# A change to a kernel

A Trainium2 kernel in Tile. Each change is traced through the code before it is run; then its result is given, and at the end why.

## The inputs

From the reference program:

~~~python
D_MODEL = 2048
BATCH = 1
SEQ = 256
DEPTH = 1
PLE_DIM = 256
BLK = 128
EPS = 1e-6
A_HEAD_DIM = 128
A_WIDTH = D_MODEL // 2
A_HEADS = A_WIDTH // A_HEAD_DIM
A_BRANCHES = ((128, 1), (512, 4), (2048, 16))
B_HEAD_DIM = 64
B_WIDTH = D_MODEL - A_WIDTH
B_HEADS = B_WIDTH // B_HEAD_DIM
B_GROUP = 8
B_KV_HEADS = B_HEADS // B_GROUP
B_WINDOW = 128
MIX_WIDTH = A_WIDTH + B_WIDTH
IN_COLS = 3 * A_WIDTH + B_WIDTH + 2 * B_KV_HEADS * B_HEAD_DIM
N_GROUPS = 4
EXPERTS_PER_GROUP = 8
N_EXPERTS = N_GROUPS * EXPERTS_PER_GROUP
TOP_K = 2
D_EXPERT = D_MODEL // 8
DEPTH_2 = 2
N_REC = (DEPTH_2 + 1) // 2
N_ATT = DEPTH_2 // 2
RG_WIDTH = 2048
RG_HEADS = 8
RG_BLOCK = RG_WIDTH // RG_HEADS
CONV_WIDTH = 4
RG_C = 8.0
HG_HEADS = 16
HG_DK = 128
HG_DV = 128
HG_QK = HG_HEADS * HG_DK
HG_WIDTH = HG_HEADS * HG_DV
HG_CHUNK = 64
REC_IN = 2 * RG_WIDTH + 2 * HG_QK + 2 * HG_WIDTH
REC_OUT = RG_WIDTH + HG_WIDTH
ATT_HEADS = 8
ATT_DH = 128
ATT_QK = ATT_HEADS * 2 * ATT_DH
ATT_BLOCK = 128
def setup_inputs(seed=0):
    out = dict(first_inputs(seed))
    for name, value in second_inputs(seed + 1).items():
        if name != "x":
            out[name + "_2"] = value
    return out
def setup_inputs(seed=0):
    import zlib
    import numpy as np
    out = dict(_drawn_inputs(seed))
    spreads = {}
    factors = {'g_ple': 8.0,
     'b_grp': 4.508,
     'b_exp': 3.9,
     'rec_norm_2': 7.664,
     'rg_conv_b_2': 3.224,
     'rg_b_gate_a_2': 8.0,
     'rg_b_gate_x_2': 8.0,
     'hg_out_norm_2': 8.0,
     'att_norm_2': 8.0,
     'att_q_norm_2': 8.0,
     'att_k_norm_2': 8.0,
     'att_sub_norm_2': 8.0}
    for name, (base, spread) in spreads.items():
        noise = np.random.default_rng([zlib.crc32(name.encode()), seed]).standard_normal(out[name].shape)
        drawn = base * np.exp(spread * noise) if base else spread * noise
        out[name] = __import__('jax').numpy.asarray(drawn.astype(out[name].dtype))
    for name, factor in factors.items():
        out[name] = (out[name] * factor).astype(out[name].dtype)
    return out
~~~

## The kernel

This version passes the check below. Parts that the changes do not touch are left out, as marked.

~~~python
import math
from collections import deque
import concourse.bass as bass
import concourse.tile as tile
import numpy as np
from concourse import mybir
from concourse._compat import with_exitstack
F32 = mybir.dt.float32
F32R = mybir.dt.float32r
I32 = mybir.dt.int32
AF = mybir.ActivationFunctionType
OP = mybir.AluOpType
AX = mybir.AxisListType
PSUM = bass.MemoryType.PSUM
D = 2048
T = 256
KD = D // 128
RAW = 4
LEAD = 3
WAIT = 2
BUDGET = (1.5, 1.7)
EPS = 1e-6
# ... lines 23 to 35 left out
class Background:
    def __init__(self, meters):
        self.live = deque()
        self.meters = meters
        self.credit = [0.0 for _ in meters]
        self.width = 2
    def add(self, gen):
        self.live.append(gen)
    def turn(self, budget, width=None):
# ... lines 45 to 47 left out
        while self.live and ran < (width or self.width) and min(self.credit) > 0:
            gen = self.live.popleft()
            more = 1
            while more and more != WAIT and min(self.credit) > 0:
# ... lines 52 to 62 left out
            ran += more != WAIT
        self.live.extendleft(reversed(stay))
    def drain(self, until=None):
        while self.live and not (until and until()):
            self.turn((10.0, 10.0))
class Products:
    def __init__(self, nc, raw, wbuf, psum, bg):
        self.nc, self.raw, self.wbuf, self.psum, self.bg = nc, raw, wbuf, psum, bg
        self.units, self.loads = [], []
        self.tiles, self.split = {}, {}
# ... lines 73 to 75 left out
    def block(self, tiles, parts, n, lhs, on_done, width=None, ahead=None):
        blk = {"n": n, "lhs": lhs, "on_done": on_done, "acc": None}
        base = len(self.loads)
        self.loads += tiles
        for i, chunks in enumerate(parts):
            self.units.append({"blk": blk, "load": base + i // 2, "half": i % 2, "chunks": chunks,
                               "first": i == 0, "last": i == len(parts) - 1, "width": width, "ahead": ahead})
    def joint(self, tiles, parts):
        base = len(self.loads)
        self.loads += tiles
        for i, (blk, chunks, first, last, width) in enumerate(parts):
            self.units.append({"blk": blk, "load": base + i // 2, "half": i % 2, "chunks": chunks,
                               "first": first, "last": last, "width": width, "ahead": None})
    def load(self, upto):
        while self.n_load < min(upto, len(self.loads)):
            t = self.raw.tile([128, 2048], F32, tag="raw", name="raw")
            self.nc.sync.dma_start(out=t, in_=self.loads[self.n_load])
            self.tiles[self.n_load] = t
            self.n_load += 1
    def prep(self, upto):
        nc = self.nc
        while self.n_prep < min(upto, len(self.units)):
            u = self.units[self.n_prep]
            self.load(u["load"] + 1)
            src = self.tiles[u["load"]][:, u["half"] * 1024:(u["half"] + 1) * 1024]
            hi = self.wbuf.tile([128, 1024], F32R, tag="wh", name="wh")
            lo = self.wbuf.tile([128, 1024], F32R, tag="wl", name="wl")
            nc.scalar.copy(hi, src)
            nc.vector.tensor_tensor(lo, src, hi.bitcast(F32), op=OP.subtract)
            self.split[self.n_prep] = (hi, lo)
            if u["ahead"]:
                for c in u["chunks"]:
                    u["ahead"](c)
            self.n_prep += 1
            if u["half"] or self.n_prep == len(self.units) or self.units[self.n_prep]["load"] != u["load"]:
                self.tiles.pop(u["load"])
                self.load(u["load"] + 1 + RAW)
            if self.n_prep == len(self.units) and self.on_prepared:
                self.on_prepared()
    def run(self, count=None):
        nc = self.nc
        end = len(self.units) if count is None else min(len(self.units), self.done + count)
        self.load(RAW)
        while self.done < end:
            u = self.units[self.done]
            self.flush()
            self.prep(self.done + LEAD + 1)
# ... lines 123 to 125 left out
            if u["first"]:
                blk["acc"] = [self.psum.tile([128, 512], F32, tag="mm", name="mm") for _ in range(2)]
            for tt in range(2):
                acc = blk["acc"][tt][:, :n]
                t = slice(tt * 128, tt * 128 + 128)
                for i, c in enumerate(u["chunks"]):
# ... lines 132 to 135 left out
                    nc.tensor.matmul(acc, xh[:, t], wh, start=st, stop=False)
                    nc.tensor.matmul(acc, xh[:, t], wl, start=False, stop=False)
                    nc.tensor.matmul(acc, xl[:, t], wh, start=False, stop=sp)
            if u["last"]:
                self.pending.append(lambda b=blk: b["on_done"](b["acc"]))
            self.done += 1
            self.bg.turn(u["width"] or BUDGET)
# ... lines 143 to 146 left out
class Kernel:
    def __init__(self, tc, ctx, ap, out):
        self.tc, self.nc, self.ctx, self.ap, self.out = tc, tc.nc, ctx, ap, out
        nc = self.nc
        self.keep = ctx.enter_context(tc.tile_pool(name="keep", bufs=1))
        self.raw = ctx.enter_context(tc.tile_pool(name="raws", bufs=RAW))
        self.wbuf = ctx.enter_context(tc.tile_pool(name="wbuf", bufs=4))
        self.act = ctx.enter_context(tc.tile_pool(name="acts", bufs=9))
        self.psum = ctx.enter_context(tc.tile_pool(name="psum", bufs=4, space=PSUM))
# ... lines 156 to 158 left out
        self.bg = Background([self.v, self.s])
        self.newton = 0
    def bank(self, tag="bg"):
        return self.psum.tile([128, 512], F32, tag=tag, name=tag)
    def a8(self, shape, dt):
        return self.act.tile(shape, dt, tag="act", name="act")
    def rsqrt(self, pool, total, n, scale, eps, name):
        v = self.v
        x = pool.tile([128, n], F32, tag="nx", name="nx")
        t = pool.tile([128, n], I32, tag="nt", name="nt")
        y = pool.tile([128, n], I32, tag=name, name=name)
        w = pool.tile([128, n], F32, tag="nw", name="nw")
        v.tensor_scalar(x, total, scale, eps, op0=OP.mult, op1=OP.add)
        v.tensor_scalar(t, x.bitcast(I32), 1, None, op0=OP.logical_shift_right)
        v.tensor_scalar(y, t, -1.0, MAGIC, op0=OP.mult, op1=OP.add)
        yf = y.bitcast(F32)
        for _ in range(3):
            v.tensor_tensor(w, yf, yf, op=OP.mult)
            v.scalar_tensor_tensor(w, w, -0.5, x, op0=OP.mult, op1=OP.mult)
            v.scalar_tensor_tensor(yf, w, 1.5, yf, op0=OP.add, op1=OP.mult)
        return yf
# ... lines 180 to 188 left out
        hi, lo = dst[:, 0, i], dst[:, 1, i]
        if scale is None:
            self.v.tensor_tensor(lo, src, hi.bitcast(F32), op=OP.subtract)
        else:
            self.v.scalar_tensor_tensor(lo, src, scale, hi.bitcast(F32), op0=OP.mult, op1=OP.subtract)
    def first(self, prod):
        nc, tc, ap, bg = self.nc, self.tc, self.ap, self.bg
        v, s, pe = self.v, self.s, nc.tensor
        keep = self.keep
        self.ident = keep.tile([128, 128], F32, name="ident")
        self.pf = keep.tile([128, ap["pf"].shape[1]], F32, name="pf")
        self.h = keep.tile([128, 2, D], F32, name="h")
        tp = self.tmp = tc.tile_pool(name="tmp1", bufs=2)
        tp = tp.__enter__()
        self.tp = tp
        cst = tp.tile([128, 3, 384], F32, name="cst", bufs=1)
        xraw = [self.a8([128, 8, T], F32) for _ in range(2)]
        self.xt = [self.a8([128, 2, 4, T], F32R) for _ in range(4)]
        sink = tp.tile([128, 16], F32, name="sink", bufs=1)
# ... lines 208 to 222 stand in the diff
                ready.add(g)
# ... lines 224 to 239 stand in the diff
        left = {"b0": 4, "b1": 4, "a0": 4, "a1": 4}
        st = {}
        def evac(name, acc):
            t = tp.tile([128, 2, 512], F32, tag=name, name=name)
            for tt in range(2):
                s.mul(t[:, tt], acc[tt], rstd[:, tt:tt + 1])
            return t
        def kv_done(acc):
            kd = tp.tile([128, 2, 2, 2, 64], F32, name="kd", bufs=1)
            vb = st["vb"] = tp.tile([128, 2, 128], F32, name="vb", bufs=1)
            for tt in range(2):
                for g in range(2):
                    s.mul(kd[:, tt, g], acc[tt][:, None, g * 64:g * 64 + 64].to_broadcast([128, 2, 64]),
                          rstd[:, tt:tt + 1])
                s.mul(vb[:, tt], acc[tt][:, 128:256], rstd[:, tt:tt + 1])
            def gen():
                ps = self.bank()
                for g in range(2):
                    for tt in range(2):
                        pe.transpose(ps[:, g * 256 + tt * 128:g * 256 + tt * 128 + 128],
                                     kd[:, tt, g].rearrange("p a b -> p (a b)"), self.ident)
                yield
                kt = st["kt"] = tp.tile([128, 2, 256], F32, name="kt", bufs=1)
                v.tensor_copy(kt.rearrange("p g t -> p (g t)"), ps)
            bg.add(gen())
# ... lines 265 to 270 stand in the diff
            yield
# ... lines 272 to 279 stand in the diff
                p = slice(64 * e, 64 * e + 64)
                b = self.bank()
                pe.matmul(b[:, 0:128], qt[p, 0:128], kt[p, g, 0:128], start=True, stop=True)
                pe.matmul(b[:, 128:384], qt[p, 128:256], kt[p, g], start=True, stop=True)
                sc.append(b)
            yield
            S = tp.tile([128, 2, 384], F32, tag="S2", name="S2", bufs=3)
            m3 = tp.tile([128, 2, 3], F32, tag="m3", name="m3", bufs=3)
            m = tp.tile([128, 2, 2], F32, tag="m", name="m", bufs=3)
            es = tp.tile([128, 2, 2], F32, tag="es", name="es", bufs=3)
            den = tp.tile([128, 2, 2], F32, tag="den", name="den", bufs=3)
            for e in range(2):
                hd = 2 * j + e
                v.scalar_tensor_tensor(S[:, e], dmb, -(2.0 ** (-8.0 * (hd + 1) / 16)), sc[e][:, :384],
                                       op0=OP.mult, op1=OP.add)
            v.tensor_reduce(m3, S.rearrange("p e (a b) -> p e a b", b=128), axis=AX.X, op=OP.max)
            sk = sink[:, 2 * j:2 * j + 2]
            v.tensor_tensor(m3[:, :, 2], m3[:, :, 1], m3[:, :, 2], op=OP.max)
            v.tensor_tensor(m, m3[:, :, 0:3:2], sk[:, :, None].to_broadcast([128, 2, 2]), op=OP.max)
            v.tensor_tensor(es, sk[:, :, None].to_broadcast([128, 2, 2]), m, op=OP.subtract)
            v.tensor_scalar(m, m, -1.0, None, op0=OP.mult)
            yield
            for e in range(2):
                s.activation(S[:, e, 0:128], S[:, e, 0:128], AF.Exp, bias=m[:, e, 0:1], accum_out=den[:, e, 0:1])
                s.activation(S[:, e, 128:384], S[:, e, 128:384], AF.Exp, bias=m[:, e, 1:2],
                             accum_out=den[:, e, 1:2])
# ... lines 306 to 314 left out
            for e in range(2):
                b = self.bank()
                for i in range(3):
                    pe.transpose(b[:, i * 128:i * 128 + 128], S[:, e, i * 128:i * 128 + 128], self.ident)
# ... lines 319 to 337 left out
        def a_head(q, k, vkey, i, hd, key):
            c0 = i * 128
            ps = self.bank()
            for tt in range(2):
                pe.transpose(ps[:, tt * 128:tt * 128 + 128], q[:, tt, c0:c0 + 128], self.ident)
                pe.transpose(ps[:, 256 + tt * 128:256 + tt * 128 + 128], k[:, tt, c0:c0 + 128], self.ident)
            yield
            qt = tp.tile([128, 256], F32, tag="qt", name="qt", bufs=3)
            kt = tp.tile([128, 256], F32, tag="kta", name="kta", bufs=3)
            s.mul(qt, ps[:, :256], 128.0 ** -0.5)
            v.tensor_copy(kt, ps[:, 256:])
            yield
            b = self.bank()
            pe.matmul(b[:, 0:128], qt[:, 0:128], kt[:, 0:128], start=True, stop=True)
            pe.matmul(b[:, 128:384], qt[:, 128:256], kt, start=True, stop=True)
# ... lines 353 to 356 left out
            v.tensor_reduce(m3, S.rearrange("p (a b) -> p a b", b=128), axis=AX.X, op=OP.max, negate=True)
            v.tensor_tensor(m3[:, 1:2], m3[:, 1:2], m3[:, 2:3], op=OP.min)
            yield
            s.activation(S[:, 0:128], S[:, 0:128], AF.Exp, bias=m3[:, 0:1])
            s.activation(S[:, 128:384], S[:, 128:384], AF.Exp, bias=m3[:, 1:2])
            yield
            den = tp.tile([128, 2], F32, tag="den", name="dena", bufs=3)
            v.scalar_tensor_tensor(S[:, 0:128], S[:, 0:128], 1.0, cma[:, 0:128], op0=OP.mult, op1=OP.mult,
                                   accum_out=den[:, 0:1])
            v.scalar_tensor_tensor(S[:, 128:384], S[:, 128:384], 1.0, cma[:, 128:384], op0=OP.mult, op1=OP.mult,
                                   accum_out=den[:, 1:2])
            v.reciprocal(den, den)
            v.tensor_scalar(S[:, 0:128], S[:, 0:128], den[:, 0:1], None, op0=OP.mult)
            v.tensor_scalar(S[:, 128:384], S[:, 128:384], den[:, 1:2], None, op0=OP.mult)
            yield
            b = self.bank()
            for t in range(3):
                pe.transpose(b[:, t * 128:t * 128 + 128], S[:, t * 128:t * 128 + 128], self.ident)
            yield
            P = S
# ... lines 377 to 383 stand in the diff
            pe.matmul(b[:, 0:128], val[:, 0, w], P[:, 0:128], start=True, stop=True)
            pe.matmul(b[:, 128:256], val[:, 0, w], P[:, 128:256], start=True, stop=False)
            pe.matmul(b[:, 128:256], val[:, 1, w], P[:, 256:384], start=False, stop=True)
            yield
            self.high(mx[hd // 4], hd % 4, b[:, :256])
            yield
            self.low(mx[hd // 4], hd % 4, b[:, :256])
            left[key] -= 1
        def qb_done(n):
            def f(acc):
                q = evac("aq", acc)
                for j in range(4):
                    bg.add(b_pair(q, n * 4 + j, f"b{n}"))
            return f
        def a_done(n, what):
            def f(acc):
                st[what, n] = evac("a" + what, acc)
                if what == "k":
                    for i in range(4):
                        bg.add(a_head(st["q", n], st["k", n], ("v", n), i, n * 4 + i, f"a{n}"))
            return f
        def mlhs(c):
            g = c // 4
            key = ("a0", "a1", "b0", "b1")[g]
# ... lines 408 to 415 stand in the diff
        def b_part(n):
            def f(acc):
                for tt in range(2):
                    o = self.h[:, tt, n * 512:n * 512 + 512]
                    v.tensor_tensor(o, acc[tt], o, op=OP.add)
            return f
        for n in range(4):
            prod.block([wout[n * 4 + i] for i in (2, 3)], two[4:], 512, mlhs, b_part(n))
        n_before = len(prod.units)
        for n in range(4):
            prod.block([wout[n * 4 + i] for i in (0, 1)], two[:4], 512, mlhs, self.h_done(n))
        return n_before
    def h_done(self, n):
        return lambda acc: self.h_block(n, acc)
N_EXP = 32
SLOTS = 64
PAIRS = N_EXP // 2
P_MOE, P_PLE, P_FIN, P_REC, P_ATT = 16, 32, 48, 64, 80
class Second(Kernel):
    def h_block(self, n, acc):
        nc, tc, ap, bg = self.nc, self.tc, self.ap, self.bg
        v, s, pe = self.v, self.s, nc.tensor
        if n == 0:
            bg.width = 2
# ... lines 440 to 450 left out
            praw = self.a8([128, 2, T], F32)
            self.pt = self.a8([128, 2, 2, T], F32R)
# ... lines 453 to 459 left out
            self.hnh = [self.a8([128, D], F32R) for _ in range(2)]
            self.hnl = [self.a8([128, D], F32R) for _ in range(2)]
        if n == 1:
            bg.add(self.pgen())
        tp = self.tp
        blk = slice(n * 512, n * 512 + 512)
        for tt in range(2):
            o = self.h[:, tt, blk]
            v.tensor_tensor(o, acc[tt], o, op=OP.add)
            junk = tp.tile([128, 512], F32, tag="junk", name="junk", bufs=1)
            s.activation(junk, o, AF.Square, accum_out=self.ssp[:, tt, n:n + 1])
# ... lines 471 to 476 left out
        def gen():
            hT = self.a8([128, 4, T], F32)
            banks = []
            for tt in range(2):
                b = self.bank()
                for i in range(4):
                    pe.transpose(b[:, i * 128:i * 128 + 128],
                                 self.h[:, tt, n * 512 + i * 128:n * 512 + i * 128 + 128], self.ident)
                banks.append(b)
            yield
            g = self.pf[:, P_MOE + 4 * n:P_MOE + 4 * n + 4]
# ... lines 488 to 498 left out
        bg.add(gen())
        if n < 3:
            bg.add(split())
        else:
            self.last_split = split
    def ple_first(self, prod):
        self.pph = [None, None]
        def done(n):
            def f(acc):
                if n % 2 == 0:
                    self.pph[n // 2] = self.a8([128, 2, 1024], F32)
                for tt in range(2):
                    self.s.mul(self.pph[n // 2][:, tt, n % 2 * 512:n % 2 * 512 + 512], acc[tt], 0.5)
            return f
        prod.on_prepared = lambda: self.moe_load(8)
        parts = []
        for n in range(4):
            blk = {"n": 512, "lhs": lambda c: (self.pt[:, 0, c], self.pt[:, 1, c]), "on_done": done(n), "acc": None}
            parts.append((blk, [0, 1], True, True, None))
        prod.joint([self.ap["w_ple"][0], self.ap["w_ple"][1]], parts)
    def moe_load(self, upto):
        upto = min(upto, PAIRS * 12)
        while self.moe_at < upto:
            k = self.moe_at
            if k % 8 < 4:
                t = self.raw.tile([128, D], F32, tag="raw", name="raw")
            else:
                t = self.tp.tile([128, D], F32, tag="rawm", name="rawm", bufs=4)
# ... lines 527 to 529 left out
    def route(self):
        nc, tp = self.nc, self.tp
# ... lines 532 to 536 left out
        before, ones = cm[:, 72:200], cm[:, 200:328]
        ss = t([2], "ss2")
        v.tensor_reduce(ss, self.ssp, axis=AX.X, op=OP.add)
        rstd = self.rsqrt(tp, ss, 2, 1.0 / D, EPS, "rstd")
        lg = t([2, 36], "lg")
        for tt in range(2):
            v.scalar_tensor_tensor(lg[:, tt], self.rbank[:, tt * 64:tt * 64 + 36], rstd[:, tt:tt + 1], self.rb,
# ... lines 544 to 576 left out
        pe.matmul(b[:, 32:64], ones, sel[:, 0], start=True, stop=False)
        pe.matmul(b[:, 32:64], before, sel[:, 1], start=False, stop=True)
        pe.matmul(b[:, 64:96], ones, sel[:, 0], start=True, stop=False)
        pe.matmul(b[:, 64:96], ones, sel[:, 1], start=False, stop=True)
        v.tensor_tensor(d2, m2, m1, op=OP.subtract)
        s.activation(d2, d2, AF.Exp)
        v.scalar_tensor_tensor(self.rk1.rearrange("p t e -> p (t e)"), b[:, 0:64], 1.0,
                               sel.rearrange("p t e -> p (t e)"), op0=OP.add, op1=OP.mult)
        yield
        v.tensor_reduce(gw, ge, axis=AX.X, op=OP.add)
        v.scalar_tensor_tensor(w1, d2, 1.0, gw, op0=OP.add, op1=OP.mult)
        v.reciprocal(w1, w1)
        v.tensor_tensor(d2, d2, w1, op=OP.mult)
        v.tensor_tensor(e1, e1, w1[:, :, None].to_broadcast([128, 2, 8]), op=OP.mult)
        v.tensor_tensor(e2, e2, d2[:, :, None].to_broadcast([128, 2, 8]), op=OP.mult)
        v.tensor_tensor(cb8, e1, e2, op=OP.add)
        v.tensor_tensor(self.comb[:, :, 0:32].rearrange("p t (g e) -> p t g e", e=8), gox,
                        cb8[:, :, None, :].to_broadcast([128, 2, 4, 8]), op=OP.mult)
        v.tensor_copy(self.comb[:, :, 32], rstd)
        most = t([1], "most")
# ... lines 597 to 604 stand in the diff
        v, s, pe = self.v, self.s, nc.tensor
        oh = tp.tile([128, 2, 2, SLOTS], F32, tag="oh", name="oh", bufs=2)
        ohr = tp.tile([128, 2, 2, SLOTS], F32R, tag="ohr" + tag, name="ohr", bufs=bufs)
        oht = tp.tile([128, T], F32R, tag="oht" + tag, name="oht", bufs=bufs)
        cw = tp.tile([128, 2], F32, tag="cw" + tag, name="cw", bufs=bufs)
        v.tensor_tensor(oh, iota[:, None, None, :].to_broadcast([128, 2, 2, SLOTS]),
                        rk1[:, :, :, None].to_broadcast([128, 2, 2, SLOTS]), op=OP.is_equal)
        s.copy(ohr.rearrange("p a b c -> p (a b c)"), oh.rearrange("p a b c -> p (a b c)"))
        yield ohr, oht, cw
        b = self.bank()
        for tt in range(2):
            pe.transpose(b[:, tt * 128:tt * 128 + 128], oh[:, tt].rearrange("p a b -> p (a b)"), self.ident)
        for tt in range(2):
            pe.matmul(b[:, 256:258], oh[:, tt].rearrange("p a b -> p (a b)"), comb[:, tt],
                      start=tt == 0, stop=tt == 1)
        for tt in range(2):
            pe.matmul(b[:, 258:259], oh[:, tt].rearrange("p a b -> p (a b)"), self.comb[:, tt, 32:33],
                      start=tt == 0, stop=tt == 1)
        v.tensor_scalar(cw[:, 1:2], b[:, 258:259], 0.5, None, op0=OP.mult)
        for e in range(2):
# ... lines 625 to 629 left out
    def gather(self, ohr, xg, q):
# ... lines 631 to 637 left out
        g = self.pf[:, P_MOE + 4 * q:P_MOE + 4 * q + 4]
# ... lines 639 to 642 left out
        for tt in range(2):
# ... lines 644 to 649 left out
    def expert_pair(self, w_in, w_out, done, xg, oht, cw, between, added):
        nc, tp = self.nc, self.tp
# ... lines 652 to 668 left out
        for k in range(2):
            pe.transpose(b[:, k * 128:k * 128 + 128], hid[:, k * 128:k * 128 + 128], self.ident)
# ... lines 671 to 688 left out
                added(n - 2)
            late = (oht, yh, yl, n)
        return late
    def experts(self, done_all, added):
        late = None
        sets, xgs, gens = {}, {}, {}
        def choose(p, part):
            if p < PAIRS:
                if part == 0:
                    gens[p] = self.slots(self.rk1[:, :, 2 * p:2 * p + 2], self.comb[:, :, 2 * p:2 * p + 2], self.iota1)
                    sets[p] = next(gens[p])
                else:
                    next(gens.pop(p))
        def take(p, q):
            if p < PAIRS:
                if q == 0:
                    xgs[p] = self.a8([128, KD, 128], F32)
                self.gather(sets[p][0], xgs[p], q)
        routing = self.route()
# ... lines 708 to 722 stand in the diff
                if 0 < i < 5:
                    take(p + 1, i - 1)
                if i == 4:
                    choose(p + 2, 0)
                if i == 5:
                    choose(p + 2, 1)
            def done(k, p=p):
                self.moe_load(12 * p + k + 8)
                if p == PAIRS - 1:
                    done_all(k)
            if p == PAIRS - 1:
                if late:
                    self.scatter(*late)
                    late = None
                self.more_than_slots()
            _, oht, cw = sets[p]
            def w_in(e, q, i, p=p):
                return self.moe_tiles[12 * p + 2 * q + e][:, i * 512:i * 512 + 512]
            def w_out(e, n, k, p=p):
# ... lines 742 to 746 left out
    def more_than_slots(self):
        nc, tc, tp = self.nc, self.tc, self.tp
        most = nc.values_load(self.most[0:1, 0:1], min_val=0, max_val=T)
        with tc.If(most > SLOTS):
            with tc.For_i(0, PAIRS, 1) as i:
# ... lines 752 to 755 left out
                xg = self.a8([128, KD, 128], F32)
                for _ in range(1, T // SLOTS):
# ... lines 758 to 764 left out
                    def half(tile_at, e, k):
                        if (tile_at, e, k) not in held:
                            t = self.wbuf.tile([128, 1024], F32, tag="wl" if e else "wh", name="whalf")
                            src = self.ap["w_moe"][bass.ds(i * 12 + tile_at + e, 1)].rearrange("a p n -> (a p) n")
                            self.nc.sync.dma_start(out=t, in_=src[:, k * 1024:k * 1024 + 1024])
                            held[tile_at, e, k] = t
                        return held[tile_at, e, k]
# ... lines 772 to 780 left out
class Third(Second):
    def squares(self, n, sums, junk):
        for tt in range(2):
            self.s.activation(junk, self.h[:, tt, n * 512:n * 512 + 512], AF.Square,
                              accum_out=sums[:, tt, n:n + 1])
    def turn_block(self, n, col, dst, wait=1):
        pe = self.nc.tensor
        for _ in range(wait):
            yield
        banks = []
        for half in range(2):
            b = self.bank()
            for i in range(2):
                for tt in range(2):
                    c = (4 * n + 2 * half + i) * 128
                    pe.transpose(b[:, i * 256 + tt * 128:i * 256 + tt * 128 + 128], self.h[:, tt, c:c + 128],
                                 self.ident)
            banks.append(b)
        yield
        x = self.a8([128, 2, 4, T], F32R)
        for f in (self.high, self.low):
            for i in range(4):
                c = col + 4 * n + i
                f(x, i, banks[i // 2][:, i % 2 * 256:i % 2 * 256 + 256], self.pf[:, c:c + 1])
        dst[n] = x
    def operand(self, groups):
        def lhs(c):
            if groups[c // 4] is None:
                self.bg.drain(lambda: groups[c // 4] is not None)
# ... lines 810 to 820 left out
        self.st = {}
    def ple_blocks(self, prod):
        ap = self.ap
        for n in range(4):
            prod.block([ap["w_ple_gate"][4 * n + i] for i in range(4)], TWO, 512, self.operand(self.xn),
                       lambda acc, n=n: self.ple_done(n, acc))
    def gf_load(self):
        self.gf = self.a8([128, D], F32)
        self.nc.sync.dma_start(out=self.gf, in_=self.ap["g_final"].to_broadcast([128, D]))
    def open_late(self):
        self.tmp = self.tc.tile_pool(name="tmp3", bufs=2)
        self.tp = self.tmp.__enter__()
    def tm(self):
        return self.tp.tile([128, 2, 512], F32, tag="tm", name="tm", bufs=5)
    def ple_done(self, n, acc):
        v, s = self.v, self.s
        if n == 0:
            r = self.rsqrt(self.tp, self.total(self.ss_n, "tot_n"), 2, 1.0 / D, EPS, "rstd")
            self.half_r = self.tp.tile([128, 2], F32, name="half_r", bufs=1)
            v.tensor_scalar(self.half_r, r, 0.5, None, op0=OP.mult)
        th, junk = self.tm(), self.tm()
        blk = slice(n * 512, n * 512 + 512)
        for tt in range(2):
            s.activation(th[:, tt], acc[tt], AF.Tanh, scale=self.half_r[:, tt:tt + 1])
        for tt in range(2):
# ... lines 846 to 850 left out
            s.activation(junk[:, 0], th[:, tt], AF.Square, accum_out=self.ss_h[:, tt, n:n + 1])
            s.activation(junk[:, 1], o, AF.Square, accum_out=self.ss_z[:, tt, n:n + 1])
        self.bg.add(self.turn_block(n, P_REC, self.x2))
        if n == 3:
            self.bg.add(self.rec_start())
    def rec_start(self):
        v, s, tp, keep, st = self.v, self.s, self.tp, self.keep, self.st
        while self.x2[3] is None:
            yield WAIT
        yield
        rf = self.rsqrt(tp, self.total(self.ss_h, "tot_h"), 2, 1.0 / D, EPS, "rf")
# ... lines 862 to 865 left out
        r2 = self.rsqrt(tp, tz, 2, 1.0 / D, EPS, "r2")
# ... lines 867 to 872 left out
        for tt in range(2):
# ... lines 874 to 877 left out
    def rg_parameters(self):
        v, s, tp = self.v, self.s, self.tp
# ... lines 880 to 882 left out
        v.tensor_scalar(self.hb, self.pf[:, BA:BA + 32], 0.5, None, op0=OP.mult)
        lam = self.pf[:, LAM:LAM + 16]
# ... lines 885 to 902 left out
        v.tensor_scalar(self.hgc, self.pf[:, HGN:HGN + 1], 0.25 * 128.0 ** -0.5, None, op0=OP.mult)
        self.one = tp.tile([128, 1], F32, name="one", bufs=1)
        v.memset(self.one, 1.0)
    def rec_blocks(self, prod):
        ap, st, bg = self.ap, self.st, self.bg
        lhs = self.operand(self.x2)
        def done(kind, i):
            def f(acc):
                if "rs" not in st:
                    bg.drain(lambda: "rs" in st)
                if (kind, i) == ("x", 0):
# ... lines 914 to 916 left out
                    self.ya = [self.a8([128, 8, T], F32) for _ in range(2)]
                    bg.add(self.rg_all())
                t = self.tm()
                for tt in range(2):
                    self.s.mul(t[:, tt], acc[tt], st["rs"][:, tt:tt + 1])
                st[kind, i] = t
                if (kind, i) == ("fq", 0):
                    bg.add(self.hg_all())
            return f
        at = 0
        for i in range(4):
            for kind in ("x", "g"):
                prod.block([ap["rec_in"][at + k] for k in range(4)], TWO, 512, lhs, done(kind, i))
                at += 4
        for i in range(8):
            for kind in ("fq", "ig"):
                prod.block([ap["rec_in"][at + k] for k in range(4)], TWO, 512, lhs, done(kind, i))
                at += 4
        self.yg = [None] * 8
        for part in range(2):
            for n in range(4):
                chunks = [[c + 16 * part for c in u] for u in TWO]
                prod.block([ap["rec_out"][8 * n + 4 * part + k] for k in range(4)], chunks, 512, self.y_lhs,
                           lambda acc, p=part, n=n: self.rec_done(p, n, acc), ahead=self.y_lhs)
    def y_lhs(self, c):
        g = c // 4
        if self.yg[g] is None:
            if g >= 4:
                key = ("yb", (g - 4) * 2 + 1)
                if key not in self.st:
                    self.bg.drain(lambda: key in self.st)
            src = (self.ya if g < 4 else self.yb)[g % 4 // 2][:, g % 2 * 4:g % 2 * 4 + 4]
            x = self.yg[g] = self.a8([128, 2, 4, T], F32R)
# ... lines 950 to 953 left out
    def rec_done(self, part, n, acc):
        for tt in range(2):
            o = self.h[:, tt, n * 512:n * 512 + 512]
            self.v.tensor_tensor(o, acc[tt], o, op=OP.add)
        if part:
# ... lines 959 to 963 left out
            self.bg.add(self.turn_block(n, P_ATT, self.x3))
            if n == 3:
                self.bg.add(self.att_start())
# ... lines 967 to 969 left out
    def rg_all(self):
        v, s, pe, st, rp, pf = self.v, self.s, self.nc.tensor, self.st, self.rp, self.pf
        def t(tag):
            return rp.tile([128, 4, T], F32, tag=tag, name=tag)
        def turned(x, half):
            b = self.bank()
            for i in range(2):
                for tt in range(2):
                    c = (2 * half + i) * 128
                    pe.transpose(b[:, i * 256 + tt * 128:i * 256 + tt * 128 + 128], x[:, tt, c:c + 128], self.ident)
            return b
        for j in range(4):
            while ("x", j) not in st:
                yield WAIT
# ... lines 984 to 986 left out
            def conv(half, b, lagged):
                for i in range(2):
# ... lines 989 to 991 left out
                    if not lagged:
                        s.activation(xc[:, k], src, AF.Identity, scale=pf[:, CW + 48 + f:CW + 49 + f],
                                     bias=pf[:, CB + f:CB + f + 1])
                        continue
                    for tap in (2, 1, 0):
                        lag = 3 - tap
                        w = CW + 16 * tap + f
                        v.scalar_tensor_tensor(xc[:, k, lag:], src[:, :T - lag], pf[:, w:w + 1], xc[:, k, lag:],
                                               op0=OP.mult, op1=OP.add)
            def gates(hh):
                banks = [self.bank() for _ in range(2)]
# ... lines 1003 to 1021 left out
            def two(hh):
                return slice(2 * hh, 2 * hh + 2)
            def gated(hh):
                c = two(hh)
                v.scalar_tensor_tensor(ti[:, c], ti[:, c], 1.0, xc[:, c], op0=OP.add, op1=OP.mult)
            def newton(hh):
                c = two(hh)
# ... lines 1029 to 1032 left out
            def gate_out(half, b, tanh):
                c = two(half)
# ... lines 1035 to 1072 left out
            while ("g", j) not in st:
                yield WAIT
# ... lines 1075 to 1098 left out
        self.yb = [self.a8([128, 8, T], F32) for _ in range(2)]
        st["rg"] = True
    def hg_all(self):
        while "rg" not in self.st:
            yield WAIT
        for gi in range(8):
            while ("fq", gi) not in self.st:
                yield WAIT
            yield from self.hg_front(gi)
    def hg_front(self, gi):
        v, s, pe, st, hp = self.v, self.s, self.nc.tensor, self.st, self.hp
# ... lines 1110 to 1129 left out
        for h in range(2):
            for tt in range(2):
                c = slice(h * 128, h * 128 + 128)
                pe.matmul(bb[:, quad(h, tt)], lf[:, tt, c], upto, start=True, stop=True)
                pe.transpose(bq[:, quad(h, tt)], q[:, tt, c], self.ident)
        yield
        bt, qt, kt = t("bt", [512]), t("qt", [512]), t("kt", [512])
# ... lines 1137 to 1139 left out
        for h in range(2):
            for tt in range(2):
                pe.transpose(bk[:, quad(h, tt)], f[:, tt, h * 128:h * 128 + 128], self.ident)
# ... lines 1143 to 1167 left out
        def weigh(w):
            if w == 1:
                xs[w] = t("th", [512])
                v.scalar_tensor_tensor(xs[w], kt, 1.0, qt, op0=OP.subtract, op1=OP.mult, reverse0=True)
                return
            xl, xr = halves(xs[w], w)
            v.tensor_tensor(xl, xl, halves(kt, w)[0], op=OP.mult)
# ... lines 1175 to 1188 left out
        def square(bank, at, w):
            x = xs.pop(w)
            small(bank, at, x if w > 1 else kt, x)
        spans(64)
        s.copy(kt, bk)
# ... lines 1194 to 1242 left out
        small(bc, 0, kt, qt)
# ... lines 1244 to 1252 left out
        while ("ig", gi) not in st:
            yield WAIT
        self.bg.add(self.hg_back(gi, pm, px, st.pop(("ig", gi))))
        yield
    def hg_back(self, gi, pm, px, ig):
# ... lines 1258 to 1272 left out
        for k in range(4):
            s.activation(y[:, 0, 0:128], bo[:, k * 128:k * 128 + 128], AF.Square, accum_out=ms[:, k:k + 1])
        yield
        r = self.rsqrt(hp, ms, 4, 0.25 / 128 / 128, EPS, "ro")
# ... lines 1277 to 1283 left out
        for h in range(2):
            for tt in range(2):
                pe.transpose(b[:, h * 256 + tt * 128:h * 256 + tt * 128 + 128], y[:, tt, h * 128:h * 128 + 128],
                             self.ident)
        yield
        at = gi % 4 * 2
# ... lines 1290 to 1294 left out
        tp = self.tp = self.tmp.__enter__()
# ... lines 1296 to 1303 left out
    def att_start(self):
        v, s, tp, keep, st = self.v, self.s, self.tp, self.keep, self.st
        while self.x3[3] is None:
            yield WAIT
        yield
        st["rx"] = self.rsqrt(tp, self.total(self.ss_x, "tot_x"), 2, 1.0 / D, EPS, "rx")
        yield
        e = tp.tile([128, 2], F32, name="lam_e")
        for i in range(2):
            v.scalar_tensor_tensor(self.lp[:, 2 * i], self.lp[:, 2 * i], 1.0, self.lp[:, 2 * i + 1],
                                   op0=OP.mult, op1=OP.mult, accum_out=e[:, i:i + 1])
# ... lines 1315 to 1320 left out
        v.tensor_copy(self.gain, self.pf[:, QN:QN + 2])
# ... lines 1322 to 1330 left out
        v.tensor_scalar(self.subc, self.pf[:, SUBN:SUBN + 2], 0.5 * (1.0 - LAM_INIT), None, op0=OP.mult)
        yield
    def att_blocks(self, prod):
        ap, st, bg = self.ap, self.st, self.bg
# ... lines 1335 to 1337 left out
        def done(kind, i):
            def f(acc):
                if "rx" not in st:
                    bg.drain(lambda: "rx" in st)
                t = self.tm()
                for tt in range(2):
                    self.s.mul(t[:, tt], acc[tt], st["rx"][:, tt:tt + 1])
                st[kind, i] = t
                if (kind, i) == ("q", 0):
                    bg.add(self.att_all())
            return f
        at = 0
        for i in range(4):
            for kind in ("q", "k", "v", "u"):
                prod.block([ap["att_in"][at + k] for k in range(4)], TWO, 512, lhs, done(kind, i))
                at += 4
        for n in range(4):
            prod.block([ap["att_out"][4 * n + k] for k in range(4)], TWO, 512, self.operand(self.ay),
                       lambda acc, n=n: self.att_done(n, acc))
    def att_done(self, n, acc):
        blk = slice(n * 512, n * 512 + 512)
        for tt in range(2):
            o = self.h[:, tt, blk]
            self.v.tensor_tensor(o, acc[tt], o, op=OP.add)
            self.nc.sync.dma_start(out=self.out[0, tt * 128:tt * 128 + 128, blk], in_=o)
    def att_all(self):
        for gi in range(4):
            while ("k", gi) not in self.st:
                yield WAIT
            yield from self.att_group(gi)
    def att_group(self, gi):
        v, s, pe, st, tp = self.v, self.s, self.nc.tensor, self.st, self.tp
# ... lines 1370 to 1373 left out
        for i, x in enumerate(qk):
            sq = t("sq", [8, 128])
            s.activation(sq.rearrange("p a b -> p (a b)"), x.rearrange("p a b -> p (a b)"), AF.Square)
# ... lines 1377 to 1379 left out
        r = self.rsqrt(tp, ms.rearrange("p a b -> p (a b)"), 16, 1.0 / 128, EPS, "rqk")
# ... lines 1381 to 1396 left out
        for i, x in enumerate(qk):
            banks = []
            for half in range(2):
                b = self.bank()
                for k in range(2):
                    for tt in range(2):
                        c = (2 * half + k) * 128
                        pe.transpose(b[:, k * 256 + tt * 128:k * 256 + tt * 128 + 128], x[:, tt, c:c + 128],
                                     self.ident)
# ... lines 1406 to 1415 left out
        self.bg.add(heads[0])
        self.bg.add(heads[1])
        while self.heads_done < 2 * gi + 2:
            yield WAIT
# ... lines 1420 to 1422 left out
        for k in range(4):
            s.activation(sq[:, 0:256], o[:, k // 2, k % 2 * 256:k % 2 * 256 + 256], AF.Square,
                         accum_out=m4[:, k:k + 1])
        yield
        r = self.rsqrt(tp, m4, 4, 1.0 / 256, 1e-5, "ro")
        while ("u", gi) not in st:
            yield WAIT
        u = st.pop(("u", gi))
        tu = t("sq", [2, 512])
        for tt in range(2):
            s.activation(tu[:, tt], u[:, tt], AF.Tanh, scale=0.5)
        yield
        for tt in range(2):
# ... lines 1436 to 1442 left out
        for half in range(2):
            b = self.bank()
            for k in range(2):
                for tt in range(2):
                    c = (2 * half + k) * 128
                    pe.transpose(b[:, k * 256 + tt * 128:k * 256 + tt * 128 + 128], o[:, tt, c:c + 128], self.ident)
            banks.append(b)
        yield
        x = self.a8([128, 2, 4, T], F32R)
# ... lines 1452 to 1457 left out
    def att_head(self, gi, h, qt, kt, rc, o):
        v, s, pe, st, tp = self.v, self.s, self.nc.tensor, self.st, self.tp
# ... lines 1460 to 1462 left out
        for i in range(2):
            b = self.bank()
            sh = 2 * h + i
            pe.matmul(b[:, 0:128], qt[:, sh, 0:128], kt[:, sh, 0:128], start=True, stop=True)
            pe.matmul(b[:, 128:384], qt[:, sh, 128:256], kt[:, sh], start=True, stop=True)
# ... lines 1468 to 1479 left out
        for i in range(2):
            for tt, c in enumerate(parts):
                s.activation(S[:, i, c], S[:, i, c], AF.Exp, scale=rc[:, tt, 2 * h + i:2 * h + i + 1],
                             bias=m[:, i, tt:tt + 1], accum_out=den[:, i, tt:tt + 1])
# ... lines 1484 to 1486 left out
        for tt, c in enumerate(parts):
# ... lines 1488 to 1490 left out
        for k in range(3):
            pe.transpose(b[:, k * 128:k * 128 + 128], S[:, 0, k * 128:k * 128 + 128], self.ident)
# ... lines 1493 to 1496 left out
        while ("v", gi) not in st:
            yield WAIT
# ... lines 1499 to 1504 left out
        for tt in range(2):
            s.mul(o[:, tt, h * 256:h * 256 + 256], b[:, tt * 256:tt * 256 + 256], w[:, 0, tt:tt + 1])
        self.heads_done += 1
    def experts_and_gate(self, prod):
        def done_all(k):
            if k == 8:
                prod.load(4)
                self.gf_load()
        def added(n):
            self.squares(n, self.ss_n, self.tp.tile([128, 512], F32, tag="junk", name="junk", bufs=1))
            for _ in self.turn_block(n, P_PLE, self.xn):
                pass
        late = self.experts(done_all, added)
        prod.prep(LEAD)
        self.scatter(*late)
        added(2)
        self.squares(3, self.ss_n, self.tp.tile([128, 512], F32, tag="junk", name="junk", bufs=1))
        self.bg.add(self.turn_block(3, P_PLE, self.xn))
        self.tmp.__exit__(None, None, None)
        self.open_late()
    def whole(self):
        prod = Products(self.nc, self.raw, self.wbuf, self.psum, self.bg)
        self.first(prod)
        self.late_setup()
        self.ple_first(prod)
        prod.run()
        prod.flush()
        self.bg.drain()
        prod = Products(self.nc, self.raw, self.wbuf, self.psum, self.bg)
        self.ple_blocks(prod)
        self.rec_blocks(prod)
        self.att_blocks(prod)
        self.experts_and_gate(prod)
        prod.run()
        prod.flush()
# ... lines 1540 to 1546 left out
def _constants():
# ... lines 1548 to 1570 left out
    return {"cst_mix": np.stack(mix, 1), "ident": np.eye(128, dtype=np.float32), "cst_moe": moe,
            "cst_rec": np.stack(rec, 1).astype(np.float32), "cst_att": np.concatenate(att, 1).astype(np.float32)}
def _layout(a):
    o = _constants()
    x = a["x"][0]
    o["xT"] = x.T.reshape(16, 128, 256).transpose(1, 0, 2)
    o["x"] = x.reshape(2, 128, 2048).transpose(1, 0, 2)
    o["pf"] = _columns([a[n] for n in (
# ... lines 1579 to 1614 left out
def kernel(**inputs):
# ... lines 1616 to 1622 left out
    out = nc.dram_tensor("out_0_dram", (1, T, D), F32, kind="ExternalOutput").ap()
# ... lines 1624 to 1627 left out
~~~

## The check

Each version is built for the chip and then run in the instruction-level simulator with its race detector on. The run must end, and the outputs must be finite and agree with the reference within bounds. A version can fail by a data race, a semaphore race, a deadlock, NaN or inf, wrong values, a read of memory that it has not written, or a refusal by the build. The simulator fills memory that was never written with NaN and refuses most reads of bytes that still belong to an earlier tile. Tile gives a tile its slot at its first write; tiles of one tag take their slots in the order in which the code first writes them, while other ready work may be reordered; a deadlock over slots is found when the kernel is built. The race detector takes semaphore waits and drains, with what follows from them, as order. Queue order serves between TensorE's matmuls and transposes, except in the row-tile case below; on another engine it does not order a compute instruction's write after an earlier compute instruction's read, whatever the distance. It also counts as data races, when nothing orders them, two engines on one PSUM bank and 32-partition quadrant, reads included; two matmuls from different row tiles of one tiling mode into one bank and quadrant; and two Pool instructions in which different Q7 cores both read or both write the same 16 partitions, the cores being counted from each operand's start partition. A wait on an engine's compute instruction covers its earlier compute instructions. Most reads of SBUF or PSUM bytes last written under another tensor's name are refused, padding included.

## Change 1, to the kernel above

~~~diff
--- before.py
+++ after.py
@@ -208,15 +208,6 @@
         win = ap["w_in"]
         two = [[2 * i, 2 * i + 1] for i in range(8)]
         four = [list(range(4 * i, 4 * i + 4)) for i in range(4)]
-        prod.block([win[0], win[1]], four, 256, lambda c: xlhs(c), lambda acc: kv_done(acc))
-        nc.sync.dma_start(out=self.pf, in_=ap["pf"])
-        for g in range(4):
-            nc.sync.dma_start(out=xraw[g // 2][:, (g % 2) * 4:(g % 2) * 4 + 4], in_=ap["xT"][:, g * 4:g * 4 + 4])
-            if g % 2 == 0:
-                prod.load(g // 2 + 1)
-        nc.sync.dma_start(out=self.h, in_=ap["x"])
-        nc.sync.dma_start(out=self.ident, in_=ap["ident"])
-        ready = set()
         def xlhs(c):
             g = c // 4
             if g not in ready:
@@ -224,16 +215,29 @@
                 for i in range(4 * g, 4 * g + 4):
                     self.hilo(self.xt[g], i % 4, xraw[g // 2][:, i % 8], self.pf[:, i:i + 1])
             return self.xt[g][:, 0, c % 4], self.xt[g][:, 1, c % 4]
+        ready = set()
+        prod.block([win[2 + i] for i in range(4)], two, 512, xlhs, lambda acc: qb_done(0)(acc), ahead=xlhs)
+        prod.block([win[0], win[1]], four, 256, xlhs, lambda acc: kv_done(acc))
+        nc.sync.dma_start(out=self.pf, in_=ap["pf"])
         for g in range(4):
-            prod.prep(g + 1)
-            xlhs(4 * g)
+            nc.sync.dma_start(out=xraw[g // 2][:, (g % 2) * 4:(g % 2) * 4 + 4], in_=ap["xT"][:, g * 4:g * 4 + 4])
+            prod.load(g + 1)
+            if g == 2:
+                nc.sync.dma_start(out=self.h, in_=ap["x"])
+        nc.sync.dma_start(out=self.ident, in_=ap["ident"])
         nc.sync.dma_start(out=cst, in_=ap["cst_mix"])
         nc.sync.dma_start(out=sink, in_=ap["sinks"].to_broadcast([128, 16]))
-        ss = tp.tile([128, 2], F32, name="ss", bufs=1)
-        junk = self.a8([128, D], F32)
-        for tt in range(2):
-            s.activation(junk, self.h[:, tt], AF.Square, accum_out=ss[:, tt:tt + 1])
-        rstd = self.rsqrt(tp, ss, 2, 1.0 / D, EPS, "rstd")
+        rstd = tp.tile([128, 2], F32, name="rstd_x", bufs=1)
+        def stats():
+            for _ in range(4):
+                yield
+            ss = tp.tile([128, 2], F32, name="ss", bufs=1)
+            junk = self.a8([128, D], F32)
+            for tt in range(2):
+                s.activation(junk, self.h[:, tt], AF.Square, accum_out=ss[:, tt:tt + 1])
+                yield
+            v.tensor_copy(rstd, self.rsqrt(tp, ss, 2, 1.0 / D, EPS, "rstd"))
+        bg.add(stats())
         dma, cma, dmb = cst[:, 0], cst[:, 1], cst[:, 2]
         mx = [self.a8([128, 2, 4, T], F32R) for _ in range(4)]
         bg.width = 3
@@ -265,6 +269,8 @@
         def b_pair(q, j, key):
             g = j // 4
             c0 = (j % 4) * 128
+            while "kt" not in st:
+                yield WAIT
             ps = self.bank()
             for tt in range(2):
                 pe.transpose(ps[:, tt * 128:tt * 128 + 128], q[:, tt, c0:c0 + 128], self.ident)
@@ -272,8 +278,6 @@
             qt = tp.tile([128, 256], F32, tag="qt", name="qt", bufs=3)
             s.mul(qt, ps[:, :256], 64.0 ** -0.5)
             yield
-            while "kt" not in st:
-                yield WAIT
             kt = st["kt"]
             sc = []
             for e in range(2):
@@ -377,7 +381,7 @@
             s.copy(P, b[:, :384])
             yield
             while vkey not in st:
-                yield WAIT
+                yield
             val = st[vkey]
             b = self.bank()
             w = slice(c0, c0 + 128)
@@ -408,8 +412,8 @@
             if left[key]:
                 bg.drain(lambda: not left[key])
             return mx[g][:, 0, c % 4], mx[g][:, 1, c % 4]
-        tile_at = 2
-        for f in [qb_done(0), qb_done(1)] + [a_done(n, w) for n in range(2) for w in "qkv"]:
+        tile_at = 6
+        for f in [qb_done(1)] + [a_done(n, w) for n in range(2) for w in "qkv"]:
             prod.block([win[tile_at + i] for i in range(4)], two, 512, xlhs, f)
             tile_at += 4
         wout = ap["w_out"]
@@ -597,8 +601,6 @@
         self.most = tp.tile([128, 1], I32, name="mosti", bufs=1)
         v.tensor_reduce(most, b[:, 64:96], axis=AX.X, op=OP.max)
         v.tensor_copy(self.most, most)
-        for _ in self.last_split():
-            pass
         yield
     def slots(self, rk1, comb, iota, tag="", bufs=3):
         nc, tp = self.nc, self.tp
@@ -708,15 +710,18 @@
         next(routing)
         choose(0, 0)
         take(0, 0)
+        take(0, 1)
+        for _ in self.last_split():
+            pass
+        take(0, 2)
         next(routing)
+        take(0, 3)
         choose(1, 0)
-        choose(0, 1)
-        choose(1, 1)
         for p in range(PAIRS):
             def between(i, p=p):
                 nonlocal late
-                if p == 0 and i < 3:
-                    take(0, i + 1)
+                if p == 0 and i in (1, 2):
+                    choose(i - 1, 1)
                 if i == 0 and late:
                     self.scatter(*late)
                     late = None
~~~

### Trace

1. Hunks in order.
 - First hunk: moves block order. `prod.block([win[2 + i] for i in range(4)], two, 512, xlhs, ..., ahead=xlhs)` now precedes the kv block (`win[0], win[1]`). Eager `prep`/`xlhs` calls go; `prod.load(g + 1)` fills tag "raw". `rstd` becomes tile `rstd_x`, written by a background generator `stats()`; `junk` (tag "act") and `ss` move into it.
 - `b_pair`: the wait on "kt" moves before the first bank.
 - `a_head`: `yield WAIT` on `vkey` becomes a plain `yield`.
 - Block list: `tile_at = 6`, one `qb_done` fewer.
 - `route`: drops `last_split`.
 - `experts`: takes 0 to 3 of pair 0 are spread around `last_split` and the second `next(routing)`; `choose(0, 1)` and `choose(1, 1)` move to `between` 1 and 2.

2. Indices. The old order used win 0-1 (kv), 2-5 (q0), 6-9 (q1). The new one uses 2-5, 0-1, then `tile_at = 6`, so q1 still gets 6-9 and the rest follow. `two` has 8 parts and 4 loads (`base + i // 2`); `four` has 4 parts and 2 loads. Every weight meets its own handler. Handlers named before their definition sit in lambdas called only from `run`, after `first` returns.

3. Raw slots. The loop calls `load(1)` to `load(4)`: four tiles in `RAW = 4` slots. `run` calls `self.load(RAW)`, which adds nothing. Load 4 comes only from `prep` after unit 1 has read tile 0 (`self.load(0 + 1 + RAW)`). No raw tile is wanted before its predecessor's reads are written. Closes.

4. Operands `xt`. Unit 0 runs `prep(4)`: units 0-3 have chunks 0-7, and `ahead` writes `xt[0]` and `xt[1]`. Unit 1 runs `prep(5)`, chunks 8-9, `xt[2]`. Unit 3 runs `prep(7)`, chunks 12-13, `xt[3]`. Each is written before `lhs` reads it, since `run` also goes through `xlhs`. The `pf` and `xraw` DMAs are issued in `first`, earlier in the code. Closes.

5. Is `rstd` written before `evac` reads it? `evac` for q0 runs from `pending` at the next `flush`, at the start of unit 8. By then `turn` has been called after units 0 to 7, eight times. `stats` needs seven resumptions: four bare yields, two squares, one finish with `v.tensor_copy(rstd, ...)`. It is the only live generator. Each turn adds about 1.5 and 1.7 of credit and goes on if `min(self.credit) > 0`. A 2048-element square is 186 + 0.833 x 2048 = 1892 ns by the Trainium skill's ScalarE page. If unused credit is forgotten, the scalar credit runs 1.7 to -0.2, then 1.5 to -0.4, then 1.3: still positive on the seventh turn, with one turn spare. If one turn takes several bare yields, it is only earlier. Lines 45-47 and 52-62 are left out, so the exact charge is not visible, but both readings put the write before unit 8. The producer `self.h` has its DMA already issued.

6. "act" slots, nine. `xraw` 2, `xt` 4, `junk` 1 make 7. `xraw` ends its reads at unit 3's `prep`, and `junk` after the two squares (its last access). The four `mx` tiles are first written at the ends of heads, later: 4 + 4 = 8 live. Had `stats` run on turn 1, `junk` would precede `xt[2]`, still 7. Closes.

7. `rsqrt(..., "rstd")` still uses tag "rstd"; its result is copied at once to `rstd_x` on VectorE, F32 to F32 in SBUF, legal. Tile orders the copy.

8. b_pair. q0 arrives at unit 8, kv at unit 12, so pairs 0-3 wait. Can the kv generator be starved behind them? A WAIT is not counted (`ran += more != WAIT`), so `turn` reaches it. No bank or "qt" slot is held during the wait, because the loop is now before `self.bank()`. With 3 "qt" slots and 4 waiting pairs, a wait after the copy would have held all three; the move removes that.

9. Does tag "aq" (2 slots) deadlock? Tiles: q0 at 8, q1 at 20, branch q at 28, branch q at 52. The third tile needs all first steps of pairs 0-3 written before unit 28. Pairs start around turn 13-14, three abreast. The visible vector work of a pair is about two 384-element ops, one 768-element reduce and small ops, a few microseconds. Fourteen turns give 21 units of vector credit, plus whatever was saved. The fourth pair needs one earlier pair to finish, about 10 steps, so about turn 24. Lines 306-337 are partly left out, so the margin is a few turns, but nothing shown breaks it. At 52, pairs 4-7 have had many more turns.

10. a_head. Heads wait on `vkey` after writing P in S. With a plain `yield`, three waiting heads fill `width` 3 and the fourth does not start, so a fourth tile from a three-slot tag such as "S2" is not asked for. Can `drain` spin for ever? `mlhs` is reached only in the wout blocks; the last v block has its `pending` entry flushed at the start of the first wout unit, before `lhs`. `vkey` is set, so the waiters advance. Older pairs stand in front in the queue. Closes.

11. Routing. The first `next(routing)` stops after `rk1`; the visible yields are that one and the final one. `take(0, q)` uses `ohr` (from `choose(0, 0)`) and quarter q of `hnh`/`hnl`, as `P_MOE + 4 * q` suggests. Quarters 0-2 were split in `h_block` for n < 3; quarter 3 comes from `last_split`, run before `take(0, 3)`. Written before read.

12. Banks: routing's `b` stays live to `tensor_reduce(most, b[:, 64:96])` in the second `next`. Between lie takes 0, 1, 2. `gather` fills 4 x 128 fp32, one 2 KiB bank per take if a single bank serves (lines 631-637 left out). That makes b + 3 = 4 of 4 "bg" slots even if none were freed, and `take(0, 3)` comes after `b`'s last read. `choose(0, 0)` takes no bank. Closes.

13. `choose(0, 1)` at `between(1)` writes `oht`, `cw` from `comb`, which the second `next` wrote. `cw` applies rstd to the hidden layer, after all four input quarters; the former `take(0, i + 1)` for i < 3 shows calls 0-2 lie between quarters. So `cw` is in time. Tag "oh" has 2 slots: pairs 0 and 1, and pair 2 asks at i == 4, after both second halves (i = 1, 2). `take(1, 0)` at i = 1 has `sets[1]` from `choose(1, 0)`. Closes.

14. Weighing. No certain fault was found. The riskiest new access is q0's `evac` reading `rstd_x`, closed by eight turns against seven steps of `stats`. Next is the "aq" slot order at unit 28, closed by the turn count with a few to spare. The forecast is that the version passes, with left-out pacing lines as the remaining doubt.

Verdict before the run: it passes the check (chance of passing: 75 in 100).

### Result

The version passed the check.

## Why change 1 passed

A near version deadlocked:

~~~text
DeadlockException: Deadlock detected!
Tile qt_456 (needed by I-457, InstActivation from kernel.py::34) is waiting for a slot of tag 'qt' (without tag= or offset=, a tile's tag is its name) of pool 'tmp1' (bufs=3); all of that tag's slots are held by qt_389, qt_391, qt_393.
Tile raw_470 (needed by I-471, InstDMACopy from kernel.py::92) is waiting for a slot of tag 'raw' (without tag= or offset=, a tile's tag is its name) of pool 'raws' (bufs=4); all of that tag's slots are held by raw_232, raw_270, raw_324, raw_399.
If the tiles on a line above must be live at the same time, raise bufs= for their tag or give some of them another tag.
  line 1629, in kernel: with tile.TileContext(nc) as tc:
~~~

From that version to this one:

~~~diff
--- before.py
+++ after.py
@@ -270,4 +270,6 @@
             g = j // 4
             c0 = (j % 4) * 128
+            while "kt" not in st:
+                yield WAIT
             ps = self.bank()
             for tt in range(2):
@@ -277,6 +279,4 @@
             s.mul(qt, ps[:, :256], 64.0 ** -0.5)
             yield
-            while "kt" not in st:
-                yield WAIT
             kt = st["kt"]
             sc = []
@@ -382,5 +382,5 @@
             yield
             while vkey not in st:
-                yield WAIT
+                yield
             val = st[vkey]
             b = self.bank()
~~~

The riskiest place is `b_pair`. This change puts the q0 block (units 0-7) before the kv block (units 8-11). The four q0 pairs are queued at unit 8, while `kv_done` runs only at unit 12. Tag "qt" has `bufs=3`.

In the near version each pair wrote `qt` and then met `yield WAIT`. Because of `ran += more != WAIT`, waiting pairs do not use up the width, so a fourth pair can start and ask for a fourth slot. The message fits: qt_456 waits on qt_389, qt_391 and qt_393. Those slots are freed only after the score matmuls, which need `kt` from the kv block, written later in the code.

The ids place this in `b_pair`. Five blocks of 96 matmuls each, 480 in all, would precede the first `a_head`. Why raw_470 waits too is not named; likely the weight splits of the held raw tiles stand behind I-457 on ScalarE.

Now `while "kt" not in st` stands before `self.bank()`, so a waiting pair holds no bank and no `qt` slot. Before the change, kv came first, which protected the late wait. One rule at work, slots given at first write in code order, is the check's; the other half is the work that stands behind I-457 on ScalarE.

On a chip. No chip run of this version is shown, and a pass in the simulator leaves that open.

The trace in hindsight. The forecast was right. Step 8 decided it: "a wait after the copy would have held all three", which the near run bears out. Recounts agree: eight turns against seven resumptions of `stats`, and "aq" tiles at units 8, 20, 28 and 52.

Steps 5, 9 and 10 rested on the left-out body of `turn`. In step 10 a bare `yield` that issues no work must not keep the inner loop running; that was not tested. Step 11 took the yields of `route` from printed lines only, and step 12 guessed one bank per `gather`.

The pass settles for the build and the simulator the "aq" margin, the pacing of `stats` and the bank count. An `a_head` stall with the old `yield WAIT` is not run on its own.

To carry over. When a change moves a producer block behind its consumers, check whether each consumer waits before or after it writes a tile from a limited tag, and whether the scheduler counts waiters against its width.
